# A change to a kernel

A Trainium2 kernel in Tile for eight cores. Each change is traced through the code before it is run; then its result is given, and at the end why.

## The inputs

From the reference program:

~~~python
D_MODEL = 1024
BATCH = 1
SEQ = 512
DEPTH = 1
D_MIX = D_MODEL
D_HG = D_MIX // 2
HG_HEAD_DIM = 128
HG_HEADS = D_HG // HG_HEAD_DIM
D_RG = D_MIX - D_HG
RG_BLOCKS = 8
RG_BLOCK_DIM = D_RG // RG_BLOCKS
RG_CONV_W = 4
RG_CONV_LEFT = RG_CONV_W // 2
RG_C = 8.0
D_FF = 2816
CHUNK = 64
EPS = 1e-6
N_MOD = 9
IN_COLS = 5 * D_HG + 2 * D_RG
kernel_name = "hymba_hgrn2_rglru_macaron_adaln"
~~~

The reference program's inputs, by name, type and shape, before any split over the cores:

~~~text
x: bfloat16 [1, 512, 1024]
c: bfloat16 [1, 1024]
w_ada: bfloat16 [1, 1024, 9216]
b_ada: bfloat16 [1, 9216]
ffn1_norm: bfloat16 [1, 1024]
ffn1_w1: bfloat16 [1, 1024, 2816]
ffn1_w3: bfloat16 [1, 1024, 2816]
ffn1_w2: bfloat16 [1, 2816, 1024]
mix_norm: bfloat16 [1, 1024]
w_in: bfloat16 [1, 1024, 3584]
hg_lb_fwd: bfloat16 [2, 512]
hg_lb_bwd: bfloat16 [2, 512]
hg_out_norm: bfloat16 [1, 128]
rg_conv_w: bfloat16 [1, 4, 512]
rg_conv_b: bfloat16 [1, 512]
rg_wa_fwd: bfloat16 [1, 8, 64, 64]
rg_ba_fwd: bfloat16 [1, 512]
rg_wx_fwd: bfloat16 [1, 8, 64, 64]
rg_bx_fwd: bfloat16 [1, 512]
rg_lam_fwd: bfloat16 [1, 512]
rg_wa_bwd: bfloat16 [1, 8, 64, 64]
rg_ba_bwd: bfloat16 [1, 512]
rg_wx_bwd: bfloat16 [1, 8, 64, 64]
rg_bx_bwd: bfloat16 [1, 512]
rg_lam_bwd: bfloat16 [1, 512]
w_out: bfloat16 [1, 1024, 1024]
ffn2_norm: bfloat16 [1, 1024]
ffn2_w1: bfloat16 [1, 1024, 2816]
ffn2_w3: bfloat16 [1, 1024, 2816]
ffn2_w2: bfloat16 [1, 2816, 1024]
final_norm: bfloat16 [1024]
~~~

## The kernel

This version passes the check below.

~~~python
import numpy as np
import ml_dtypes
from concourse import mybir
import concourse.bass as bass
F32 = mybir.dt.float32
BF = mybir.dt.bfloat16
U8 = mybir.dt.uint8
AF = mybir.ActivationFunctionType
OP = mybir.AluOpType
ET = mybir.EngineType
G8 = [list(range(8))]
EPS = 1e-6
W8 = ("core_a", "core_b", "hbm")
NPBF = ml_dtypes.bfloat16
LV = 7
LNEXP = "natural_log_exp_and_others"
EXPTH = "exp_and_others"
SILUSET = "silu_and_others"
def input_shard_spec():
    s = {
        "ffn1_w1": (None, None, W8), "ffn1_w3": (None, None, W8), "ffn1_w2": (None, W8, None),
        "ffn2_w1": (None, None, W8), "ffn2_w3": (None, None, W8), "ffn2_w2": (None, W8, None),
        "rg_conv_w": (None, None, W8), "rg_conv_b": (None, W8),
    }
    for d in ("fwd", "bwd"):
        s["rg_wa_" + d] = (None, W8, None, None)
        s["rg_wx_" + d] = (None, W8, None, None)
        s["rg_ba_" + d] = (None, W8)
        s["rg_bx_" + d] = (None, W8)
        s["rg_lam_" + d] = (None, W8)
    return s
def _tables():
    i = np.arange(128)
    u, t = i[:, None], i[None, :]
    X = u ^ t
    fl, ms = [], []
    s64, t64 = (i % 64)[:, None], np.arange(64)[None, :]
    X64 = s64 ^ t64
    for d in (0, 1):
        le = (u <= t) if d == 0 else (u >= t)
        cols = []
        for lv in range(LV):
            m = 1 << lv
            bit = ((t & m) != 0) ^ bool(d)
            cols.append((X < m) & (le == bit))
        cols.append(le)
        cols.append(~le)
        e = np.arange(64)
        for a in (0, 1):
            pl = np.zeros((128, 128), np.float32)
            pl[e + 64 * a, e + 64 * d] = 0.5
            cols.append(pl)
        cols.append((i // 64 == 1 - d)[:, None])
        fl.append(np.concatenate([c.astype(np.float32) for c in cols], 1))
        mk = [X64 == 0]
        for lv in range(LV - 1):
            m = 1 << lv
            strict = (s64 < t64) if d == 0 else (s64 > t64)
            mk.append((X64 >= m) & (X64 < 2 * m) & strict)
        mk.append(np.broadcast_to((i < 64)[:, None] if d == 0 else (i >= 64)[:, None], (128, 64)))
        ms.append(np.concatenate([c.astype(np.uint8) for c in mk], 1))
    return np.stack(fl).astype(NPBF), np.stack(ms)
def _static():
    i = np.arange(128)
    ident = (i[:, None] == i[None, :]).astype(np.float32)
    dup = ((i[:, None] % 64) == (i[None, :] % 64)).astype(np.float32)
    return np.concatenate([ident, dup, np.ones((128, 128), np.float32)], 1).astype(NPBF)
def kernel(tc, ins, outs):
    with tc.manual_schedule(engines={ET.Activation, ET.PE, ET.DVE, ET.SP, ET.Pool}):
        _body(tc, ins, outs)
def _body(tc, ins, outs):
    nc = tc.nc
    V, S, P, T, Q = nc.vector, nc.scalar, nc.gpsimd, nc.tensor, nc.sync
    out = outs[0]
    tabs_np, mask_np = _tables()
    ntab = tabs_np.shape[2]
    tabs_d = nc.inline_tensor(tabs_np, name="tabs")
    mask_d = nc.inline_tensor(mask_np, name="msk")
    stat_d = nc.inline_tensor(_static(), name="stat")
    with (
        tc.sbuf_pool(name="sb", bufs=1) as sb,
        tc.sbuf_pool(name="wk", bufs=2) as wk,
        tc.psum_pool(name="psp", bufs=3) as psp,
        tc.psum_pool(name="pse", bufs=2) as pse,
        tc.psum_pool(name="pss", bufs=2) as pss_,
        tc.psum_pool(name="ps1", bufs=1) as ps1,
    ):
        ring = [0]
        def psum(name="p", dt=F32, shape=(128, 512), pool=None):
            if pool is None:
                pool = (psp, pse, pss_, psp, pse, pss_, psp)[ring[0] % 7]
                ring[0] += 1
            return pool.tile(list(shape), dt, name=name, tag="p")
        def warm(n, rhs, pool=None):
            d = psum("pw", pool=pool) if pool else ps1.tile([128, 512], F32, name="po")
            for _ in range(n):
                T.matmul(d[:], lhsT=rhs[:, 0:128], rhs=rhs, start=True, stop=True)
        kp = lambda ap: ap.rearrange("(k p) c -> p k c", p=128)
        rows = lambda ap: ap.rearrange("(j p) -> j p", p=128)
        zer = sb.tile([128, 512], BF, name="zer")
        st1 = sb.tile([32, 128], BF, name="st1")
        st2 = sb.tile([64, 128], BF, name="st2")
        V.memset(st1[:], 0.0)
        V.memset(zer[:], 0.0)
        V.memset(st2[:], 0.0)
        stat = sb.tile([128, 384], BF, name="stat")
        ident, dup, ones = stat[:, 0:128], stat[:, 128:256], stat[:, 256:384]
        x_sb = sb.tile([128, 4, 1024], BF, name="x_sb", tag="hev2")
        for j in range(4):
            Q.dma_start(out=x_sb[:, j, :], in_=ins["x"][0, j * 128:(j + 1) * 128, :])
        S.dma_start(out=stat[:], in_=stat_d[:, :])
        S.dma_start(out=st1[0:8, :], in_=rows(ins["c"][0]))
        S.dma_start(out=st1[8:16, :], in_=rows(ins["ffn1_norm"][0]))
        pid = Q.partition_id()
        head = pid // 2
        dr = pid % 2
        Q.dma_start(out=st1[16:18, :], in_=rows(ins["b_ada"][0, bass.ds(pid * 256, 256)]))
        wadaA = sb.tile([128, 8, 256], BF, name="wadaA")
        Q.dma_start(out=wadaA[:], in_=kp(ins["w_ada"][0])[:, :, bass.ds(pid * 256, 256)])
        xo = sb.tile([64, 1024], BF, name="xo")
        w1, w3, w2 = [None, None], [None, None], [None, None]
        def load_ffn(n, gate=None):
            f = "ffn%d_" % (n + 1)
            w1[n] = sb.tile([128, 8, 352], BF, name=f + "w1", tag="w1")
            w3[n] = sb.tile([128, 8, 352], BF, name=f + "w3", tag="w3")
            w2[n] = sb.tile([128, 3, 1024], BF, name=f + "w2", tag="w2")
            if gate is not None:
                for w in (w1[n], w3[n], w2[n]):
                    V.tensor_copy(w[0:1, 0, 0:1], gate)
            r1, r3 = kp(ins[f + "w1"][0]), kp(ins[f + "w3"][0])
            for k in (slice(0, 4), slice(4, 8)):
                if n == 0 and k.start:
                    yield
                Q.dma_start(out=w1[n][:, k, :], in_=r1[:, k, :])
                Q.dma_start(out=w3[n][:, k, :], in_=r3[:, k, :])
            Q.dma_start(out=w2[n][:, 0:2, :], in_=kp(ins[f + "w2"][0, 0:256]))
            Q.dma_start(out=w2[n][0:96, 2, :], in_=ins[f + "w2"][0, 256:352])
        loads1 = load_ffn(0)
        next(loads1)
        Q.dma_start(out=st2[0:7, :], in_=rows(ins["b_ada"][0, bass.ds(pid * 896 + 2048, 896)]))
        Q.dma_start(out=st2[33:35, :], in_=ins["hg_lb_fwd"][:, bass.ds(head * 128, 128)])
        Q.dma_start(out=st2[35:37, :], in_=ins["hg_lb_bwd"][:, bass.ds(head * 128, 128)])
        gates = [(P if j == 2 or i == 0 and j == 1 else Q, st2[37 + j:38 + j, 64 * i:64 * i + 64], ins["rg_%s_%s" % (nm, d)][0:1, :])
                 for i, d in enumerate(("fwd", "bwd")) for j, nm in enumerate(("ba", "bx", "lam"))]
        for eng, o, i in gates:
            if eng is Q:
                Q.dma_start(out=o, in_=i)
        pool_small = [(o, i) for eng, o, i in gates if eng is P]
        mhalf = sb.tile([128, 2], F32, name="mhalf")
        epst = sb.tile([128, 2], F32, name="epst")
        P.memset(mhalf[:, 0:1], -0.5)
        P.memset(mhalf[:, 1:2], -1.0)
        P.memset(epst[:, 0:1], EPS)
        P.memset(epst[:, 1:2], 1e-18)
        P.dma_start(out=st2[8:16, :], in_=rows(ins["mix_norm"][0]))
        P.dma_start(out=st2[16:24, :], in_=rows(ins["ffn2_norm"][0]))
        P.dma_start(out=st2[24:32, :], in_=rows(ins["final_norm"]))
        P.dma_start(out=st2[32:33, :], in_=ins["hg_out_norm"][0:1, :])
        for a in (0, 64):
            P.dma_start(out=st2[40:44, a:a + 64], in_=ins["rg_conv_w"][0])
            P.dma_start(out=st2[44:45, a:a + 64], in_=ins["rg_conv_b"][0:1, :])
        def mods_mm(w, ntile, name):
            pm = psum("pm" + name)
            for j in range(ntile):
                for k in range(8):
                    T.matmul(pm[:, j:j + 1], lhsT=w[:, k, j * 128:(j + 1) * 128], rhs=cs[:, k:k + 1],
                             start=(k == 0), stop=(k == 7))
            return pm
        def mods_send(pm, ntile, bias, name):
            mine = sb.tile([128, ntile], F32, name="mm" + name)
            V.tensor_tensor(mine[:], pm[:, 0:ntile], bias, OP.add)
            ev = sb.tile([128, 8, ntile], F32, name="me" + name)
            with tc.collective(replica_groups=G8, shared_outs=[ev[:]], sems=1, stream="m" + name) as cc:
                inc = cc.remote_dma_broadcast_einops(ev[:], mine[:], remote_sem=cc.sems[0], repeat="R p f -> S p R f")
                cc.wait_inc(cc.sems[0], inc, acquire=[ev[:]])
            return mine, ev[:].rearrange("p r j -> p (r j)")
        ssq = sb.tile([128, 4], F32, name="ssq")
        mse = sb.tile([128, 4], F32, name="mse")
        rst = sb.tile([128, 4], F32, name="rst")
        xT = sb.tile([128, 8, 512], BF, name="xT", tag="fe")
        def square(j):
            scr = wk.tile([128, 1024], BF, name="scr")
            xj = x_sb[:, j, :]
            if j != 1:
                S.activation(scr[:], xj, AF.Square, accum_out=ssq[:, j:j + 1])
            else:
                V.scalar_tensor_tensor(scr[:], xj, 1.0, xj, OP.mult, OP.mult, accum_out=ssq[:, j:j + 1])
        def rstd(j):
            V.tensor_scalar(mse[:, j:j + 1], ssq[:, j:j + 1], 1.0 / 1024, EPS, OP.mult, OP.add)
            P.tensor_tensor(rst[:, j:j + 1], mse[:, j:j + 1], mhalf[:, 0:1], OP.pow)
            if j != 1:
                o, i = pool_small.pop()
                P.dma_start(out=o, in_=i)
        def scale(j):
            xj = x_sb[:, j, :]
            V.tensor_scalar(xj, xj, rst[:, j:j + 1], None, OP.mult)
        def turn(j):
            pt = psum("pt%d" % j, BF, (128, 8, 128))
            for k in range(8):
                T.transpose(pt[:, k, :], x_sb[:, j, k * 128:(k + 1) * 128], ident)
            return pt
        def place(j, pt, a, b, eng):
            eng(xT[:, a:b, j * 128:(j + 1) * 128], pt[:, a:b, :])
        S.preload_act_table_set(SILUSET)
        warm(8, zer[:])
        square(0)
        rstd(0)
        square(1)
        p1 = psum("pst1", BF, (128, 32))
        T.transpose(p1[:], st1[:], ident[0:32, 0:32])
        rstd(1)
        scale(0)
        v1 = sb.tile([128, 18], F32, name="v1")
        V.tensor_copy(v1[:], p1[:, 0:18])
        cs = sb.tile([128, 8], BF, name="cs")
        square(2)
        S.activation(cs[:], v1[:, 0:8], AF.Silu)
        square(3)
        rstd(2)
        scale(1)
        pt0 = turn(0)
        pt1 = turn(1)
        place(0, pt0, 0, 8, S.copy)
        scale(2)
        rstd(3)
        place(1, pt1, 0, 8, V.tensor_copy)
        scale(3)
        pt2 = turn(2)
        warm(1, zer[:])
        pm = mods_mm(wadaA, 2, "a")
        place(2, pt2, 0, 8, S.copy)
        mineA, evA = mods_send(pm, 2, v1[:, 16:18], "a")
        pt3 = turn(3)
        warm(2, zer[:])
        V.tensor_copy(w1[0][0:1, 4, 0:1], mineA[0:1, 0:1])
        V.tensor_copy(w3[0][0:1, 4, 0:1], mineA[0:1, 0:1])
        place(3, pt3, 0, 8, V.tensor_copy)
        ga1 = sb.tile([128, 8], F32, name="ga1")
        V.scalar_tensor_tensor(ga1[:], evA[:, 8:16], 1.0, v1[:, 8:16], OP.add, OP.mult)
        wa = sb.tile([128, 128], BF, name="wa")
        wx = sb.tile([128, 128], BF, name="wx")
        rxp = sb.tile([128, 516], BF, name="rxp")
        V0 = sb.tile([128, 4, 128], BF, name="V0")
        V1 = sb.tile([128, 4, 128], BF, name="V1")
        f3 = sb.tile([128, 3, 512], BF, name="f3")
        Sin = sb.tile([128, 4, 128], BF, name="Sin")
        for t in (wa, wx, rxp, V0, V1, Sin):
            P.memset(t[:], 0.0)
        P.memset(f3[:, 1, :], 1.0)
        vdr = V.partition_id() % 2
        pdr = P.partition_id() % 2
        for _ in loads1:
            pass
        Q.dma_start(out=xo[:], in_=ins["x"][0, bass.ds(pid * 64, 64), :])
        wadaB = sb.tile([128, 8, 896], BF, name="wadaB", tag="wbig")
        Q.dma_start(out=wadaB[:], in_=kp(ins["w_ada"][0])[:, :, bass.ds(pid * 896 + 2048, 896)])
        win = sb.tile([128, 8, 512], BF, name="win")
        wg = sb.tile([128, 8, 512], BF, name="wg")
        winr = kp(ins["w_in"][0])
        Q.dma_start(out=win[:, :, 128:256], in_=winr[:, :, bass.ds(dr * 512 + head * 128 + 512, 128)])
        Q.dma_start(out=win[:, :, bass.ds(dr * 64 + 384, 64)], in_=winr[:, :, bass.ds(pid * 64 + 3072, 64)])
        Q.dma_start(out=win[:, :, bass.ds(448 - dr * 64, 64)], in_=winr[:, :, bass.ds(pid * 64 + 2560, 64)])
        Q.dma_start(out=win[:, :, 0:128], in_=winr[:, :, bass.ds(head * 128, 128)])
        tabs = sb.tile([128, ntab], BF, name="tabs")
        Q.dma_start(out=tabs[:], in_=tabs_d.rearrange("d p c -> p d c")[:, bass.ds(dr, 1), :].rearrange("p d c -> p (d c)"))
        msk = sb.tile([128, 8, 64], U8, name="msk")
        Q.dma_start(out=msk[:].rearrange("p l t -> p (l t)"), in_=mask_d.rearrange("d p c -> p d c")[:, bass.ds(dr, 1), :].rearrange("p d c -> p (d c)"))
        for tl, nm in ((wa, "wa"), (wx, "wx")):
            Q.dma_start(out=tl[0:64, 0:64], in_=ins["rg_%s_fwd" % nm][0, 0])
            Q.dma_start(out=tl[64:128, 64:128], in_=ins["rg_%s_bwd" % nm][0, 0])
        Q.dma_start(out=win[:, :, 256:384], in_=winr[:, :, bass.ds(head * 128 + 1536, 128)])
        h1 = sb.tile([128, 8, 512], BF, name="h1", tag="hev")
        for k in range(8):
            if k % 3 == 1:
                S.activation(h1[:, k, :], xT[:, k, :], AF.Identity, scale=ga1[:, k:k + 1], bias=evA[:, k:k + 1])
            else:
                V.tensor_scalar(h1[:, k, :], xT[:, k, :], ga1[:, k:k + 1], evA[:, k:k + 1], OP.mult, OP.add)
        MT = [(0, 128), (128, 128), (256, 96)]
        FORD = [0, 4, 1, 5, 2, 6, 3, 7]
        PC = [(0, 2), (2, 4), (4, 6), (6, 7), (7, 8)]
        def ffn_up(n, rhs, ksplit, mid=None, late=None, after=None):
            hid = sb.tile([128, 3, 512], BF, name="hid%d" % n, tag="hid")
            acc = [(psum("pa"), psum("pb")) for _ in MT]
            def mm(mi, which, k):
                m0, mw = MT[mi]
                w = (w1, w3)[which][n]
                T.matmul(acc[mi][which][0:mw, :], lhsT=w[:, k, m0:m0 + mw], rhs=rhs(k), start=(k == 0), stop=(k == 7))
            for k in range(ksplit):
                for mi in range(3):
                    for which in range(2):
                        mm(mi, which, k)
                if k == 1 and after:
                    after()
            for mi, (m0, mw) in enumerate(MT):
                for which in range(2):
                    for k in range(ksplit, 8):
                        mm(mi, which, k)
                pa, pb = acc[mi]
                sl = wk.tile([128, 512], BF, name="sl")
                if late is None:
                    S.activation(sl[0:mw], pa[0:mw, :], AF.Silu)
                    V.tensor_tensor(hid[0:mw, mi, :], sl[0:mw], pb[0:mw, :], OP.mult)
                else:
                    rsb, bias = late
                    za = wk.tile([128, 512], F32, name="za")
                    V.tensor_tensor(za[0:mw], pa[0:mw, :], rsb[0:mw], OP.mult)
                    S.activation(sl[0:mw], za[0:mw], AF.Silu, bias=bias[0:mw, mi:mi + 1])
                    zb = wk.tile([128, 512], BF, name="zb")
                    V.tensor_tensor(zb[0:mw], pb[0:mw, :], rsb[0:mw], OP.mult)
                    V.scalar_tensor_tensor(hid[0:mw, mi, :], zb[0:mw], bias[0:mw, 3 + mi:4 + mi], sl[0:mw], OP.add, OP.mult)
                if mi == 1 and mid is not None:
                    mid()
            return hid
        def residual(xold, sums, gate, ga, name, send, lag=2, last=False, filler=None, defer=None, sel=slice):
            xnew = sb.tile([128, 8, 64], F32, name="x" + name, tag="xres" + name[-1])
            xg = sb.tile([128, 8, 64], BF, name="xg" + name, tag="xg")
            sq = wk.tile([128, 8, 2, 64] if last else [128, 8, 64], BF, name="sq%d" % last)
            pss = ps1.tile([128, 1 if last else 64], F32, name="po")
            def ss(a, b):
                for d in range(a, b):
                    if last:
                        T.matmul(pss[:], lhsT=sq[:, d].rearrange("p e t -> p (e t)"), rhs=ones[:, 0:1],
                                 start=(d == 0), stop=(d == 7))
                    else:
                        T.matmul(pss[:], lhsT=ones, rhs=sq[:, d, :], start=(d == 0), stop=(d == 7))
            def turn_out(c):
                pt = psum("pfin", BF, (128, 128))
                for h in range(2):
                    T.transpose(pt[h * 64:h * 64 + 64, :], xg[:, c + 4 * h, :], ident)
                S.copy(fin[:, c * 128:c * 128 + 128], pt[:])
                send(c)
            if last:
                fin = send.fin
            late = []
            for a, b, pr in sums:
                if len(late) >= lag:
                    ss(*late.pop(0))
                late.append((a, b))
                ds = sel(a, b)
                if gate is None:
                    V.tensor_tensor(xnew[:, ds, :], pr[:].rearrange("p (d t) -> p d t", t=64), xold[:, ds, :], OP.add)
                else:
                    for d in range(a, b):
                        V.scalar_tensor_tensor(xnew[:, d, :], pr[:, (d - a) * 64:(d - a + 1) * 64], gate[:, d:d + 1],
                                               xold[:, d, :], OP.mult, OP.add)
                xin = xnew[:, ds, :]
                if last:
                    xin = xin.unsqueeze(2).broadcast_to([128, b - a, 2, 64])
                S.activation(sq[:, a:b], xin, AF.Square)
                V.tensor_tensor(xg[:, ds, :], xnew[:, ds, :], ga[:, ds].unsqueeze(2).broadcast_to([128, b - a, 64]), OP.mult)
                if not last:
                    send(xg, a, b)
            n = 1 if last else 64
            def end():
                if filler:
                    filler[1]()
                if last:
                    turn_out(0)
                for ab in late:
                    ss(*ab)
                r = norm(n)
                return r
            rr = None if last else sb.tile([128, 1, 64], BF, name="rr" + name)
            def norm(n):
                ms = wk.tile([128, n], F32, name="ms%d" % n)
                S.activation(ms[:], pss[:], AF.Ln, scale=1.0 / 1024, bias=epst[:, 0:1])
                if last:
                    rs = sb.tile([128, 1], F32, name="rs" + name)
                    S.activation(rs[:], ms[:], AF.Exp, scale=-0.5)
                    for c in range(1, 4):
                        turn_out(c)
                    return rs
                S.activation(rr[:, 0, :], ms[:], AF.Exp, scale=-0.5)
                send(rr, None, None)
                if filler:
                    filler[2]()
                return xnew, xg, rr
            if defer is not None:
                defer.append(end)
                return xnew, xg, rr
            return end()
        class Gather:
            def __init__(self, name, pieces, tag):
                self.ev = sb.tile([128, 8, 8, 64], BF, name="hev" + name, tag=tag)
                self.er = sb.tile([128, 1, 8, 64], BF, name="her" + name)
                self.pieces, self.incs = pieces, []
                self.outs = [self.ev[:], self.er[:]]
                self.n = len(pieces) + 1
            def start(self, cc, sems):
                self.cc, self.sems = cc, sems
            def send(self, t, a, b):
                dst = self.er[:] if a is None else self.ev[:, a:b]
                src = t[:] if a is None else t[:, a:b, :]
                inc = self.cc.remote_dma_broadcast_einops(dst, src, remote_sem=self.sems[len(self.incs)],
                                                          repeat="R p d t -> S p d R t")
                self.incs.append((inc, dst))
            @property
            def hv(self):
                return self.ev[:].rearrange("p d r t -> p d (r t)")
            def finish(self, part=slice(None)):
                for s_, (inc, dst) in list(zip(self.sems, self.incs))[part]:
                    self.cc.wait_inc(s_, inc, acquire=[dst])
                f = lambda ap: ap.rearrange("p d r t -> p d (r t)")
                return f(self.ev[:]), f(self.er[:])
        def ffn_out(n, hid, xold, gate, ga, name, before=None, filler=None, gat=None):
            if before:
                before()
            rcv = [sb.tile([128, 8, b - a, 64], BF, name="yrcv%d%d" % (n, a), tag="yrcv%d" % a) for a, b in PC]
            snd = [sb.tile([128, b - a, 512], BF, name="ysnd%d%d" % (n, a), tag="ysnd%d" % a) for a, b in PC]
            order = range(8) if gat else FORD
            sel = slice if gat else lambda a, b: slice(FORD[a], FORD[b - 1] + 1, 4 if b > a + 1 else 1)
            if gat is None:
                fin = sb.tile([128, 512], BF, name="fin")
                fe = sb.tile([128, 8, 512], BF, name="fe", tag="fe")
                fr = sb.tile([128, 8, 1], F32, name="fr")
            more = gat.outs if gat else [fe[:], fr[:]]
            nmore = gat.n if gat else 5
            with tc.collective(replica_groups=G8, shared_outs=[r[:] for r in rcv] + more, sems=len(PC) + nmore, stream="y") as cc:
                incs = []
                pys = {}
                if gat:
                    gat.start(cc, cc.sems[len(PC):])
                def mm(dt, k):
                    if dt not in pys:
                        pys[dt] = psum("py")
                    mw = MT[k][1]
                    T.matmul(pys[dt][:], lhsT=w2[n][0:mw, k, dt * 128:(dt + 1) * 128], rhs=hid[0:mw, k, :],
                             start=(k == 0), stop=(k == 2))
                for dt in order[0:3]:
                    mm(dt, 0)
                    mm(dt, 1)
                for q, (a, b) in enumerate(PC):
                    for i in range(a, b):
                        dt = order[i]
                        for k in range(2 if i < 3 else 0, 3):
                            mm(dt, k)
                        py, to, sc_ = pys[dt], snd[q][:, i - a, :], gate[:, dt:dt + 1]
                        if i in (2, 4, 6, 7):
                            S.activation(to, py[:], AF.Copy, scale=sc_)
                        else:
                            V.tensor_scalar(to, py[:], sc_, None, OP.mult)
                    incs.append(cc.remote_dma_broadcast_einops(rcv[q][:], snd[q][:], remote_sem=cc.sems[q],
                                                               rearrange="R p d (S t) -> S p R d t"))
                for q in range(len(PC)):
                    cc.wait_inc(cc.sems[q], incs[q], acquire=[rcv[q][:]])
                def sums():
                    for q, (a, b) in enumerate(PC):
                        pr = psum("pr", F32, (128, (b - a) * 64), pool=pss_ if gat else None)
                        if gat and q >= 2:
                            filler[0](q - 2)
                        for r in range(8):
                            T.matmul(pr[:], lhsT=ident, rhs=rcv[q][:, r].rearrange("p d t -> p (d t)"), start=(r == 0), stop=(r == 7))
                        yield a, b, pr
                if gat:
                    xnew, xg, rr = residual(xold, sums(), None, ga, name, gat.send, filler=filler)
                    return (xnew, xg, rr) + gat.finish(slice(1, None))
                sems, fincs = cc.sems[len(PC):], []
                def fsend(c):
                    cs_ = slice(c * 128, c * 128 + 128)
                    fincs.append((cc.remote_dma_broadcast_einops(fe[:, :, cs_], fin[:, cs_], remote_sem=sems[len(fincs)],
                                                                 repeat="R p f -> S p R f"), fe[:, :, cs_]))
                fsend.fin = fin
                rs = residual(xold, sums(), None, ga, name, fsend, lag=3, last=True, sel=sel)
                fincs.append((cc.remote_dma_broadcast_einops(fr[:], rs[:], remote_sem=sems[4], repeat="R p f -> S p R f"), fr[:]))
                for s_, (inc, dst) in zip(sems, fincs):
                    cc.wait_inc(s_, inc, acquire=[dst])
                return fe, fr
        v2 = sb.tile([128, 45], F32, name="v2")
        xcur = sb.tile([128, 8, 64], F32, name="x0T", tag="xres0")
        hb = sb.tile([128, 2], F32, name="hb")
        gnh = sb.tile([128, 1], F32, name="gnh")
        lbd = sb.tile([128, 2], F32, name="lbd")
        cdiag = sb.tile([128, 4, 128], BF, name="cdiag")
        tb = lambda i, n=1: tabs[:, i * 128:(i + n) * 128]
        def mid():
            p2 = psum("pst2", BF, (128, 64))
            T.transpose(p2[:], st2[:], ident[0:64, 0:64])
            V.tensor_copy(v2[:], p2[:, 0:45])
            pxo = psum("pxo", BF, (128, 512))
            for k in range(8):
                T.transpose(pxo[:, k * 64:(k + 1) * 64], xo[:, k * 128:(k + 1) * 128], ident[0:64, 0:64])
            V.tensor_copy(xcur[:].rearrange("p d t -> p (d t)"), pxo[:])
            V.tensor_scalar(hb[:], v2[:, 37:39], 0.5, None, OP.mult)
            V.tensor_scalar(gnh[:], v2[:, 32:33], 0.5, None, OP.mult)
            V.tensor_tensor(lbd[:], v2[:, 33:36:2], v2[:, 34:37:2], OP.subtract)
        hid = ffn_up(0, lambda k: h1[:, k, :], 4, mid)
        pm = mods_mm(wadaB, 7, "b")
        _, evB = mods_send(pm, 7, v2[:, 0:7], "b")
        nlam = sb.tile([128, 1], F32, name="nlam")
        S.activation(nlam[:], v2[:, 39:40], AF.Softplus, scale=-1.0)
        S.preload_act_table_set(LNEXP)
        lbe_ = sb.tile([128, 2], F32, name="lbe_")
        S.activation(lbe_[:], lbd[:], AF.Exp)
        lbs = sb.tile([128, 2], F32, name="lbs")
        lb = sb.tile([128, 1], F32, name="lb")
        c2 = sb.tile([128, 2], F32, name="c2")
        nc4 = sb.tile([128, 1], F32, name="nc4")
        hsn = sb.tile([128, 2], F32, name="hsn")
        gm = sb.tile([128, 4, 8], F32, name="gm")
        rxm = sb.tile([128, 1], F32, name="rxm")
        cwm = sb.tile([128, 4], F32, name="cwm")
        def before_sums():
            V.tensor_scalar(gm[:, 3, :], evB[:, 0:8], 0.5, None, OP.mult)
            V.scalar_tensor_tensor(gm[:, 0, :], evB[:, 16:24], 1.0, v2[:, 8:16], OP.add, OP.mult)
            V.tensor_copy(sh23[:, 0, :], evB[:, 8:16])
        def params():
            V.tensor_scalar(lbe_[:], lbe_[:], 1.0, None, OP.add)
            V.reciprocal(lbs[:], lbe_[:])
            V.tensor_copy(lb[:], lbs[:, bass.ds(vdr, 1)])
            V.tensor_scalar(c2[:, 0:1], lb[:], -0.5, 0.5, OP.mult, OP.add)
            V.tensor_scalar(c2[:, 1:2], lb[:], -0.25, 0.25, OP.mult, OP.add)
            V.tensor_scalar(nc4[:], lb[:], 0.25, -0.25, OP.mult, OP.add)
            V.tensor_copy(rxm[:], tabs[:, 1408:1409])
            V.tensor_scalar(cwm[:], v2[:, 40:44], rxm[:], None, OP.mult)
            for j in range(4):
                V.tensor_scalar(cdiag[:, j, :], dup, cwm[:, j:j + 1], None, OP.mult)
        def params2():
            V.tensor_scalar(hsn[:, 0:1], nlam[:, 0:1], -4.0, None, OP.mult)
            V.tensor_scalar(hsn[:, 1:2], nlam[:, 0:1], 4.0, None, OP.mult)
            V.scalar_tensor_tensor(gm[:, 1, :], evB[:, 40:48], 1.0, v2[:, 16:24], OP.add, OP.mult)
            V.tensor_scalar(gm[:, 2, :], evB[:, 48:56], 0.5, None, OP.mult)
            V.tensor_copy(sh23[:, 1, :], evB[:, 32:40])
        sh23 = sb.tile([128, 2, 8], BF, name="sh23")
        brow = sb.tile([1, 128], BF, name="brow")
        fb = sb.tile([128, 3], F32, name="fb")
        pfb = [None]
        PJ = [("pf", 128), ("prg", 384), ("pq", 0)]
        def shift_mm(i):
            if pfb[0] is None:
                pfb[0] = psum("pfb", F32, (128, 3), pool=pse)
            c0 = PJ[i][1]
            for k in range(8):
                T.matmul(pfb[0][:, i:i + 1], lhsT=win[:, k, c0:c0 + 128], rhs=sh23[:, 0, k:k + 1], start=(k == 0), stop=(k == 7))
        pjs = {}
        def pj(i, k):
            nm, c0 = PJ[i]
            if i not in pjs:
                pjs[i] = psum(nm, pool=psp)
            T.matmul(pjs[i][:], lhsT=win[:, k, c0:c0 + 128], rhs=g2.hv[:, k, :], start=(k == 0), stop=(k == 7))
        def early():
            g2.finish(slice(0, 1))
            for i in range(3):
                pj(i, 0)
        def late_ops():
            V.tensor_scalar(fb[:, 0:1], pfb[0][:, 0:1], 0.5, None, OP.mult)
            V.tensor_copy(fb[:, 1:3], pfb[0][:, 1:3])
            params()
            params2()
        g2 = Gather("2", PC, "hev")
        xcur, xg, rr, hv, er = ffn_out(0, hid, xcur, gm[:, 3, :], gm[:, 0, :], "1", before_sums, (shift_mm, early, late_ops), g2)
        RS = er[:, 0, :]
        SGt = sb.tile([1, 512], BF, name="SGt")
        SG = SGt[:]
        P.tensor_tensor(SG, er[0:1, 0, :], mhalf[0:1, 1:2].broadcast_to([1, 512]), OP.pow)
        S.preload_act_table_set(EXPTH)
        ho = sb.tile([128, 8, 64], BF, name="ho")
        V.tensor_tensor(ho[:], xg[:], rr[:, 0:1, :].broadcast_to([128, 8, 64]), OP.mult)
        V.tensor_tensor(ho[:], ho[:], sh23[:, 0, :].unsqueeze(2).broadcast_to([128, 8, 64]), OP.add)
        wout = sb.tile([128, 8, 1024], BF, name="wout", tag="wbig")
        def proj(c0, name):
            pp = psum(name)
            for k in range(8):
                T.matmul(pp[:], lhsT=win[:, k, c0:c0 + 128], rhs=hv[:, k, :], start=(k == 0), stop=(k == 7))
            return pp
        flat = lambda t: t[:].rearrange("p c v -> p (c v)")
        osnd = [sb.tile([128, 512], BF, name="osnd%d" % i) for i in range(2)]
        rc = [sb.tile([128, 8, 64], BF, name="orcv%d" % i) for i in range(2)]
        g3 = Gather("3", [(0, 2), (2, 4), (4, 6), (6, 8)], "hev2")
        with tc.collective(replica_groups=G8, shared_outs=[r[:] for r in rc] + g3.outs, sems=2 + g3.n, stream="o") as cc:
            incs = {}
            g3.start(cc, cc.sems[2:])
            def send(i):
                incs[i] = cc.remote_dma_broadcast_einops(rc[i][:], osnd[i][:], remote_sem=cc.sems[i],
                                                         rearrange="R p (S t) -> S p R t")
            def expo(lv):
                pe = psum("pe", pool=pse)
                for c in range(4):
                    T.matmul(pe[:, c * 128:(c + 1) * 128], lhsT=lg[:, c, :], rhs=tb(lv), start=True, stop=True)
                E = sb.tile([128, 512], BF, name="E%d" % lv)
                S.activation(E[:], pe[:], AF.Exp)
                return E
            def scores(get_k, get_q, cross):
                pS = psum("pS", F32, (128, 256), pool=pss_)
                for c in range(4):
                    for h in range(2):
                        g = 1 - h if cross else h
                        ks = slice(c * 128 + h * 64, c * 128 + h * 64 + 64)
                        qs = slice(c * 128 + g * 64, c * 128 + g * 64 + 64)
                        T.matmul(pS[h * 64:(h + 1) * 64, c * 64:(c + 1) * 64], lhsT=get_k[:, ks], rhs=get_q[:, qs],
                                 start=True, stop=True)
                return pS
            mb = lambda i: msk[:, i, :].unsqueeze(1).broadcast_to([128, 4, 64])
            p3 = lambda p: p[:].rearrange("p (c t) -> p c t", t=64)
            qk = sb.tile([128, 3, 512], BF, name="qk")
            qT, kT = qk[:, 0, :], qk[:, 1, :]
            A = sb.tile([128, 2, 4, 64], BF, name="A")
            EE, MM, SS = {}, {}, {}
            def mk(lv, eng=V, dr_=None):
                m = 1 << lv
                MM[lv] = sb.tile([128, 512], BF, name="M%d" % lv)
                win2 = lambda t: t[:].rearrange("p a t -> p (a t)")[:, bass.ds((1 - (vdr if dr_ is None else dr_)) * 512, 1024)]
                for h in range(2):
                    v = lambda t: t.rearrange("p (b h i) -> p b h i", h=2, i=m)[:, :, h, :]
                    half = slice(h * 512, (h + 1) * 512)
                    e = EE[lv][:] if lv else win2(f3)[:, half]
                    eng.tensor_tensor(v(MM[lv][:]), v(e), v(win2(qk)[:, half]), OP.mult)
            def sc(lv):
                SS[lv] = scores(MM[lv], MM[lv], lv == 6)
            def put(lv):
                if lv == 6:
                    V.tensor_tensor(A[:, 1], p3(SS[lv]), mb(7), OP.mult)
                else:
                    V.copy_predicated(A[:, 0], mb(lv + 1), p3(SS[lv]))
            for k in range(1, 8):
                pj(0, k)
            for k in range(1, 8):
                pj(1, k)
            for k in range(1, 8):
                pj(2, k)
            pf, prg, pq = pjs[0], pjs[1], pjs[2]
            pbv = psum("pbv", F32, (1, 128), pool=pse)
            for k in range(8):
                T.matmul(pbv[:], lhsT=sh23[:, 0, k:k + 1], rhs=win[:, k, 256:384], start=(k == 0), stop=(k == 7))
            S.copy(brow[:], pbv[:])
            pv = ps1.tile([128, 512], F32, name="po")
            def values(c):
                for k in range(8):
                    T.matmul(pv[:, c * 128:(c + 1) * 128], lhsT=hv[:, k, c * 128:(c + 1) * 128], rhs=win[:, k, 256:384],
                             start=(k == 0), stop=False)
                T.matmul(pv[:, c * 128:(c + 1) * 128], lhsT=SG[:, c * 128:(c + 1) * 128], rhs=brow[:], start=False, stop=True)
            values(0)
            zf = sb.tile([128, 512], F32, name="zf", tag="t1")
            V.tensor_tensor(zf[:], pf[:], RS, OP.mult)
            fth = sb.tile([128, 512], F32, name="fth", tag="t2")
            S.activation(fth[:], zf[:], AF.Tanh, scale=0.5, bias=fb[:, 0:1])
            V.tensor_copy(wg[0:1, 0, 0:1], er[0:1, 0, 0:1])
            V.tensor_copy(wout[0:1, 0, 0:1], er[0:1, 0, 0:1])
            Q.dma_start(out=wg[:], in_=winr[:, :, 2048:2560])
            Q.dma_start(out=wout[:], in_=kp(ins["w_out"][0]))
            for _ in load_ffn(1, gate=er[0:1, 0, 0:1]):
                pass
            S.preload_act_table_set(LNEXP)
            f1 = sb.tile([128, 512], F32, name="f1")
            V.tensor_scalar(f1[:], fth[:], 1.0, 1e-18, OP.add, OP.max)
            lgT = sb.tile([128, 512], BF, name="lgT")
            S.activation(lgT[:], f1[:], AF.Ln, scale=c2[:, 0:1], bias=lb[:])
            S.preload_act_table_set(EXPTH)
            V.tensor_scalar(kT, fth[:], nc4[:], c2[:, 1:2], OP.mult, OP.add)
            V.tensor_tensor(kT, kT, RS, OP.mult)
            P.tensor_scalar(f3[:, 0, :], f1[:], c2[:, 0:1], lb[:], OP.mult, OP.add)
            P.tensor_copy(f3[:, 2, :], f3[:, 0, :])
            zr = sb.tile([128, 512], BF, name="zr")
            V.tensor_tensor(zr[:], prg[:], RS, OP.mult)
            V.tensor_scalar(rxp[:, 2:514], zr[:], fb[:, 1:2], None, OP.add)
            zq = sb.tile([128, 512], BF, name="zq")
            V.tensor_tensor(zq[:], pq[:], RS, OP.mult)
            V.tensor_scalar(zq[:], zq[:], fb[:, 2:3], None, OP.add)
            gx2 = sb.tile([128, 512], F32, name="gx2")
            gx = rxp[:, 2:514]
            P.tensor_tensor(gx2[:], gx, gx, OP.mult)
            P.tensor_scalar(gx2[:], gx2[:], 0.044715, 1.0, OP.mult, OP.add)
            P.tensor_tensor(gx2[:], gx2[:], gx, OP.mult)
            qth = sb.tile([128, 512], BF, name="qth")
            S.activation(qth[:], zq[:], AF.Tanh, scale=0.5)
            plg = psum("plg", BF, (128, 512), pool=psp)
            for j in range(4):
                T.transpose(plg[:, j * 128:(j + 1) * 128], lgT[:, j * 128:(j + 1) * 128], ident)
            lg = sb.tile([128, 4, 128], BF, name="lg")
            V.tensor_copy(flat(lg), plg[:])
            pc = psum("pc", pool=psp)
            for j in range(4):
                T.matmul(pc[:], lhsT=cdiag[:, j, :], rhs=rxp[:, j:j + 512], start=(j == 0), stop=(j == 3))
            xc = sb.tile([128, 512], BF, name="xc")
            V.tensor_scalar(xc[0:64, :], pc[0:64, :], v2[0:64, 44:45], None, OP.add)
            V.tensor_scalar(xc[64:128, ::-1], pc[64:128, :], v2[64:128, 44:45], None, OP.add)
            V.scalar_tensor_tensor(qk[:, 0, :], qth[:], 1.0, zq[:], OP.add, OP.mult)
            EE[6] = expo(6)
            EE[5] = expo(5)
            values(1)
            V.tensor_copy(qk[:, 2, :], qk[:, 0, :])
            mk(0, P, pdr)
            mk(6)
            EE[4] = expo(4)
            EE[3] = expo(3)
            values(2)
            pr_ = psum("pr_", pool=psp)
            T.matmul(pr_[:], lhsT=wa[:], rhs=xc[:], start=True, stop=True)
            pi_ = psum("pi_", pool=psp)
            T.matmul(pi_[:], lhsT=wx[:], rhs=xc[:], start=True, stop=True)
            S0 = scores(kT, qT, False)
            V.tensor_tensor(A[:, 0], p3(S0), mb(0), OP.mult)
            mk(5)
            sc(6)
            values(3)
            put(6)
            mk(4)
            tr = sb.tile([128, 512], F32, name="tr", tag="t2")
            S.activation(tr[:], pr_[:], AF.Tanh, scale=0.5, bias=hb[:, 0:1])
            ti = sb.tile([128, 512], BF, name="ti")
            S.activation(ti[:], pi_[:], AF.Tanh, scale=0.5, bias=hb[:, 1:2])
            ix = sb.tile([128, 512], BF, name="ix")
            P.tensor_scalar(ix[:], ti[:], 1.0, None, OP.add)
            P.tensor_tensor(ix[:], ix[:], xc[:], OP.mult)
            sc(0)
            put(0)
            EE[2] = expo(2)
            sc(5)
            put(5)
            mk(3)
            aa = sb.tile([128, 512], F32, name="aa")
            S.activation(aa[:], tr[:], AF.Exp, scale=hsn[:, 0:1], bias=hsn[:, 0:1])
            a2 = sb.tile([128, 512], F32, name="a2")
            P.tensor_tensor(a2[:], aa[:], aa[:], OP.mult)
            th_ = sb.tile([128, 512], F32, name="th_")
            S.activation(th_[:], tr[:], AF.Tanh, scale=hsn[:, 1:2], bias=hsn[:, 1:2])
            EE[1] = expo(1)
            sc(4)
            put(4)
            mk(2)
            pR = psum("pR", pool=psp)
            T.matmul(pR[:], lhsT=tb(8), rhs=flat(lg), start=True, stop=True)
            eR = sb.tile([128, 512], BF, name="eR")
            S.activation(eR[:], pR[:], AF.Exp)
            EC = expo(7)
            Qh = sb.tile([128, 512], BF, name="Qh")
            P.tensor_tensor(Qh[:], EC[:], qT, OP.mult)
            sc(3)
            put(3)
            mk(1)
            S.copy(V0[0:64].rearrange("p c v -> p (c v)"), pv[0:64, :])
            S.copy(V1[64:128].rearrange("p c v -> p (c v)"), pv[64:128, :])
            pk = psum("pk", BF, (128, 512), pool=psp)
            for j in range(4):
                T.transpose(pk[:, j * 128:(j + 1) * 128], kT[:, j * 128:(j + 1) * 128], ident)
            kh = sb.tile([128, 4, 128], BF, name="kh")
            V.tensor_tensor(flat(kh), eR[:], pk[:], OP.mult)
            sc(2)
            put(2)
            pD = ps1.tile([128, 4], F32, name="po")
            for c in range(4):
                T.matmul(pD[:, c:c + 1], lhsT=lg[:, c, :], rhs=ones[:, 0:1], start=True, stop=True)
            D = sb.tile([128, 4], F32, name="D")
            S.activation(D[:], pD[:], AF.Exp)
            gth = sb.tile([128, 512], F32, name="gth", tag="t1")
            S.activation(gth[:], gx2[:], AF.Tanh, scale=0.7978845608028654)
            gel = sb.tile([128, 512], BF, name="gel")
            P.tensor_scalar(gth[:], gth[:], 1.0, None, OP.add)
            P.tensor_tensor(gel[:], gth[:], gx, OP.mult)
            pU = psum("pU", pool=psp)
            for c in range(4):
                T.matmul(pU[:, c * 128:(c + 1) * 128], lhsT=kh[:, c, :], rhs=V0[:, c, :], start=True, stop=False)
                T.matmul(pU[:, c * 128:(c + 1) * 128], lhsT=kh[:, c, :], rhs=V1[:, c, :], start=False, stop=True)
            pU3 = pU[:].rearrange("p (c v) -> p c v", v=128)
            phys = [vdr * (3 - 2 * i) + i for i in range(4)]
            Sst = sb.tile([128, 3, 128], F32, name="Sst")
            sc(1)
            put(1)
            V.scalar_tensor_tensor(a2[:], a2[:], 1.0, th_[:], OP.add, OP.mult)
            V.tensor_copy(Sst[:, 0:1, :], pU3[:, bass.ds(phys[0], 1), :])
            for i in range(1, 4):
                V.tensor_copy(Sin[:, bass.ds(phys[i], 1), :], Sst[:, i - 1:i, :])
                if i < 3:
                    V.scalar_tensor_tensor(Sst[:, i, :], Sst[:, i - 1, :], D[:, bass.ds(phys[i], 1)],
                                           pU3[:, bass.ds(phys[i], 1), :].rearrange("p c v -> p (c v)"), OP.mult, OP.add)
            pgo = psum("pgo", F32, (128, 256), pool=psp)
            for h in range(4):
                for k in range(8):
                    T.matmul(pgo[:, h * 64:(h + 1) * 64], lhsT=wg[:, k, h * 128:(h + 1) * 128], rhs=ho[:, k, :],
                             start=(k == 0), stop=(k == 7))
            gth2 = sb.tile([128, 256], F32, name="gth2")
            S.activation(gth2[:], pgo[:], AF.Tanh, scale=0.5)
            S.preload_act_table_set(LNEXP)
            S.activation(a2[:], a2[:], AF.Ln, scale=0.25, bias=epst[:, 1:2])
            sq_ = sb.tile([128, 512], BF, name="sq_")
            S.activation(sq_[:], a2[:], AF.Exp, scale=0.5)
            po = ps1.tile([128, 512], F32, name="po")
            for c in range(4):
                c0 = c * 128
                t0, t1 = slice(c0, c0 + 64), slice(c0 + 64, c0 + 128)
                T.matmul(po[:, c0:c0 + 128], lhsT=Sin[:, c, :], rhs=Qh[:, c0:c0 + 128], start=True, stop=False)
                T.matmul(po[:, t0], lhsT=V0[:, c, :], rhs=A[:, 0, c, :], start=False, stop=False)
                T.matmul(po[:, t0], lhsT=V1[:, c, :], rhs=A[:, 1, c, :], start=False, stop=False)
                T.matmul(po[:, t1], lhsT=V1[:, c, :], rhs=A[:, 0, c, :], start=False, stop=False)
                T.matmul(po[:, t1], lhsT=V0[:, c, :], rhs=A[:, 1, c, :], start=False, stop=True)
            V.tensor_copy(osnd[0][:], po[:])
            send(0)
            pb3 = psum("pb3", F32, (128, 6), pool=pse)
            for w in range(2):
                for mi, (m0, mw) in enumerate(MT):
                    for k in range(8):
                        T.matmul(pb3[0:mw, w * 3 + mi:w * 3 + mi + 1], lhsT=(w1, w3)[w][1][:, k, m0:m0 + mw], rhs=sh23[:, 1, k:k + 1],
                                 start=(k == 0), stop=(k == 7))
            sg = sb.tile([128, 4, 64], F32, name="sg")
            V.scalar_tensor_tensor(sg[:].rearrange("p h t -> p (h t)"), gth2[:], 1.0, pgo[:], OP.add, OP.mult)
            V.tensor_scalar(sg[:], sg[:], gnh[:], None, OP.mult)
            uu = sb.tile([128, 512], BF, name="uu")
            V.tensor_tensor(uu[:], sq_[:], ix[:], OP.mult)
            hh = sb.tile([128, 512], BF, name="hh")
            V.tensor_tensor_scan(hh[:], aa[:], uu[:], 0.0, OP.mult, OP.add)
            ph = psum("ph", pool=psp)
            T.matmul(ph[:], lhsT=tb(9), rhs=hh[:], start=True, stop=False)
            T.matmul(ph[:], lhsT=tb(10), rhs=hh[:, ::-1], start=False, stop=True)
            r5 = [r[:].rearrange("p (h e) t -> p h e t", e=2) for r in rc]
            om = sb.tile([128, 2, 4, 64], BF, name="om")
            cc.wait_inc(cc.sems[0], incs[0], acquire=[rc[0][:]])
            V.tensor_tensor(om[:, 0], r5[0][:, :, 0, :], r5[0][:, :, 1, :], OP.add)
            so = sb.tile([128, 4, 64], BF, name="so")
            S.activation(so[:], om[:, 0], AF.Square)
            V.tensor_tensor(osnd[1][:], gel[:], ph[:], OP.mult)
            send(1)
            V.tensor_tensor(sg[:], sg[:], om[:, 0], OP.mult)
            pso = psum("pso", F32, (128, 256), pool=psp)
            T.matmul(pso[:], lhsT=ones, rhs=so[:].rearrange("p h t -> p (h t)"), start=True, stop=True)
            mo = sb.tile([128, 256], F32, name="mo")
            S.activation(mo[:], pso[:], AF.Ln, scale=1.0 / 128, bias=epst[:, 0:1])
            ro = sb.tile([128, 256], F32, name="ro")
            S.activation(ro[:], mo[:], AF.Exp, scale=-0.5)
            og = sb.tile([128, 4, 64], BF, name="og")
            V.tensor_tensor(og[:], sg[:], ro[:].rearrange("p (h t) -> p h t", t=64), OP.mult)
            b3 = sb.tile([128, 6], F32, name="b3")
            V.memset(b3[:], 0.0)
            for w in range(2):
                V.tensor_copy(b3[:, w * 3:w * 3 + 2], pb3[:, w * 3:w * 3 + 2])
                V.tensor_copy(b3[0:96, w * 3 + 2:w * 3 + 3], pb3[0:96, w * 3 + 2:w * 3 + 3])
            cc.wait_inc(cc.sems[1], incs[1], acquire=[rc[1][:]])
            V.tensor_tensor(om[:, 1], r5[1][:, :, 0, :], r5[1][:, :, 1, :], OP.add)
            pyo = [psum("pyo", F32, (128, 128)) for _ in range(4)]
            for py in pyo:
                T.matmul(py[:], lhsT=zer[:, 0:128], rhs=zer[:, 0:128], start=True, stop=False)
            def wo(dt, half):
                for k in range(half * 4, half * 4 + 4):
                    r_ = og[:, k, :] if k < 4 else om[:, 1, k - 4, :]
                    T.matmul(pyo[dt // 2][:, dt % 2 * 64:dt % 2 * 64 + 64], lhsT=wout[:, k, dt * 128:(dt + 1) * 128], rhs=r_,
                             start=False, stop=(dt % 2 == 1 and half == 1 and k == 7))
            for dt in range(8):
                wo(dt, 0)
            after = []
            def mix_sums():
                for q in range(4):
                    wo(2 * q, 1)
                    wo(2 * q + 1, 1)
                    yield 2 * q, 2 * q + 2, pyo[q]
            xcur, _, _ = residual(xcur, mix_sums(), evB[:, 24:32], gm[:, 1, :], "2", g3.send, lag=5, defer=after)
            warm(5, zer[:], psp)
            hv3, _ = g3.finish(slice(0, 4))
            def rest():
                after[0]()
                S.preload_act_table_set(SILUSET)
                g3.finish(slice(4, 5))
            hid2 = ffn_up(1, lambda k: hv3[:, k, :], 4, late=(g3.er[:, 0].rearrange("p r t -> p (r t)"), b3), after=rest)
        S.preload_act_table_set(LNEXP)
        fe, fr = ffn_out(1, hid2, xcur, gm[:, 2, :], v2[:, 24:32], "3")
        ov = out[0].rearrange("(r t) (h f) -> h t r f", t=64, h=2)
        for r0, r1 in ((0, 1), (1, 3), (3, 5), (5, 8)):
            for r in range(r0, r1):
                V.tensor_scalar(fe[:, r, :], fe[:, r, :], fr[:, r, :], None, OP.mult)
            Q.dma_start(out=ov[0][:, r0:r1, :], in_=fe[0:64, r0:r1, :])
            S.dma_start(out=ov[1][:, r0:r1, :], in_=fe[64:128, r0:r1, :])
~~~

## The check

Each version is built for the chip and then run in the instruction-level simulator with its race detector on. The run must end, and the outputs must be finite and agree with the reference within bounds. A version can fail by a data race, a semaphore race, a deadlock, NaN or inf, wrong values, a read of memory that it has not written, or a refusal by the build. The simulator fills memory that was never written with NaN and refuses most reads of bytes that still belong to an earlier tile. Tile gives a tile its slot at its first write; tiles of one tag take their slots in the order in which the code first writes them, while other ready work may be reordered; a deadlock over slots is found when the kernel is built.

## Change 1, to the kernel above

~~~diff
--- before.py
+++ after.py
@@ -146,10 +146,9 @@
             if eng is Q:
                 Q.dma_start(out=o, in_=i)
         pool_small = [(o, i) for eng, o, i in gates if eng is P]
-        mhalf = sb.tile([128, 2], F32, name="mhalf")
+        mhalf = sb.tile([128, 1], F32, name="mhalf")
         epst = sb.tile([128, 2], F32, name="epst")
-        P.memset(mhalf[:, 0:1], -0.5)
-        P.memset(mhalf[:, 1:2], -1.0)
+        P.memset(mhalf[:], -0.5)
         P.memset(epst[:, 0:1], EPS)
         P.memset(epst[:, 1:2], 1e-18)
         P.dma_start(out=st2[8:16, :], in_=rows(ins["mix_norm"][0]))
@@ -551,7 +550,6 @@
         RS = er[:, 0, :]
         SGt = sb.tile([1, 512], BF, name="SGt")
         SG = SGt[:]
-        P.tensor_tensor(SG, er[0:1, 0, :], mhalf[0:1, 1:2].broadcast_to([1, 512]), OP.pow)
         S.preload_act_table_set(EXPTH)
         ho = sb.tile([128, 8, 64], BF, name="ho")
         V.tensor_tensor(ho[:], xg[:], rr[:, 0:1, :].broadcast_to([128, 8, 64]), OP.mult)
@@ -621,18 +619,20 @@
             pbv = psum("pbv", F32, (1, 128), pool=pse)
             for k in range(8):
                 T.matmul(pbv[:], lhsT=sh23[:, 0, k:k + 1], rhs=win[:, k, 256:384], start=(k == 0), stop=(k == 7))
-            S.copy(brow[:], pbv[:])
             pv = ps1.tile([128, 512], F32, name="po")
             def values(c):
                 for k in range(8):
                     T.matmul(pv[:, c * 128:(c + 1) * 128], lhsT=hv[:, k, c * 128:(c + 1) * 128], rhs=win[:, k, 256:384],
                              start=(k == 0), stop=False)
                 T.matmul(pv[:, c * 128:(c + 1) * 128], lhsT=SG[:, c * 128:(c + 1) * 128], rhs=brow[:], start=False, stop=True)
-            values(0)
             zf = sb.tile([128, 512], F32, name="zf", tag="t1")
             V.tensor_tensor(zf[:], pf[:], RS, OP.mult)
             fth = sb.tile([128, 512], F32, name="fth", tag="t2")
             S.activation(fth[:], zf[:], AF.Tanh, scale=0.5, bias=fb[:, 0:1])
+            S.copy(brow[:], pbv[:])
+            with nc.allow_low_precision(reason="operand of a bf16 matmul"):
+                V.reciprocal(SG, er[0:1, 0, :])
+            values(0)
             V.tensor_copy(wg[0:1, 0, 0:1], er[0:1, 0, 0:1])
             V.tensor_copy(wout[0:1, 0, 0:1], er[0:1, 0, 0:1])
             Q.dma_start(out=wg[:], in_=winr[:, :, 2048:2560])
~~~

### Trace

1. The diff, hunk by hunk.
 - Hunk 1: `mhalf` shrinks from [128, 2] to [128, 1]; the two column memsets become `P.memset(mhalf[:], -0.5)`.
 - Hunk 2: the Pool `pow` that wrote `SG` (SBUF [1, 512] bf16) is removed.
 - Hunk 3: `S.copy(brow[:], pbv[:])` and `values(0)` move below the `fth` activation; `V.reciprocal(SG, er[0:1, 0, :])` is added under `allow_low_precision`. Tags touched: `po` in ps1, `p` in pse; no semaphore is named.

2. Who still reads column 1 of `mhalf`? `rstd` uses `mhalf[:, 0:1]` only, in `P.tensor_tensor(rst[:, j:j + 1], mse[:, j:j + 1], mhalf[:, 0:1], OP.pow)`. The only user of `mhalf[:, 1:2]` was the removed pow. Column 0 is still -0.5, written on Pool before the first pow. Nothing reads past the width.

3. Does the reciprocal give the old value? Old: er^(-1), with er the gathered bf16 `rr`, exp(-0.5 ln(mean+eps)), positive and finite. New: 1/er. Both store into bf16, so any difference is at most around a rounding. `SG` times `brow` adds the shift divided by the rstd, to be multiplied by rstd later; the meaning is the same.

4. Is the operand legal? Output `SGt[:]` is [1, 512] bf16 in SBUF; input `er[0:1, 0, :]` is one partition by 512, where `er` is `p d (r t)` of a [128,1,8,64] tile. Shapes are equal at [1, 512], both start at partition 0, and there is a single tensor input. The kernel already calls `V.reciprocal(lbs[:], lbe_[:])` in F32. A bf16 output could meet a precision check of the builder; the line is inside `nc.allow_low_precision(reason=...)`. The Trainium skill states that VectorE computes in FP32 internally and converts stream elements, so bf16 in and out is an ordinary use. The name `nc` is bound by `nc = tc.nc`, and nothing in `_body` rebinds it; `nc4` is another name.

5. Is `er` landed before the reciprocal? `gat.finish(slice(1, None))` waits on sems for pieces 1 to 4 and for `er`, with `acquire=[dst]`, before `ffn_out` returns. The earlier VectorE line `V.tensor_tensor(zf[:], pf[:], RS, OP.mult)` reads the same tile. The acquisition precedes both.

6. Who writes `SG` before the matmul reads it? `values(0)` now follows the reciprocal in code order, and its last matmul has `lhsT=SG[:, 0:128]`. `values(1..3)` are later. Tile tracks the VectorE write against the TensorE read. `brow` likewise is written by ScalarE before `values(0)`.

7. Can the manual order on the queues make a cycle? PE: pj matmuls for 0, 1, 2, then `pbv`, then `values(0)`. V: `zf` needs `pf`, then the reciprocal needs `er`, both earlier. S: `fth` needs `zf` and `fb`, then `brow` needs `pbv`. `zf` needs no value produced by `values(0)`; `values(0)` needs `brow`, which sits behind `fth`, behind `zf`, behind `pf`. All edges point backward in code. PE's next work after `values(0)` is `plg`, which needs `lgT`, later than all of these. No cycle.

8. Do PSUM slots change? `pv` is the single `po` slot; its first write is now later in text, but no other `po` tile is written between its tile() and `values(0)`: the previous holder is the `pss` of `residual`, whose reader is the `Ln`, and the next is `pD`, after both `S.copy(V0...)`/`V1` reads. `pbv` in pse holds its slot until `brow`; pse has two. The next pse tiles are the `pe` of `expo(6)` and of `expo(5)`, after `brow` in code. `pfb`, also in pse, is read by `late_ops` earlier. Pool order is unaltered: psp and pss first writes keep their sequence.

9. Does `S.copy` meet a table trouble after moving? It sits after Tanh under EXPTH and before the LNEXP preload. The Trainium skill says copy is a filler function in every set, so the move needs no other table.

10. Is accumulation disturbed in `pv`? Each `values(c)` opens with start on k=0 and stops with the SG matmul before the next c begins, so groups stay sequential in the bank. Column blocks already finished keep their data when bits are cleared. `T.matmul` of the other kinds goes to different tiles between, as before.

11. Does dropping the Pool op remove a needed wait? Pool's next `P.` line is `P.tensor_scalar(f3[:, 0, :], f1[:], ...)`, with its own dependencies on `f1`, `c2` and `lb`. `er`'s slot has its own name and is not reused, so no release hung on Pool. `SGt` is bufs=1, written once.

12. Weighing: the riskiest new access is the bf16 reciprocal on one partition, closed by the `allow_low_precision` wrapper and the preceding `finish` acquire. The forecast is that the version builds and agrees with the reference.

Verdict before the run: it passes the check (chance of passing: 93 in 100).

### Result

The version passed the check.

## Why change 1 passed

A near version read memory that it had not written, or went out of bounds:

~~~text
concourse.bass_interp.WorkerFailure: Worker process crashed during simulation: 1 (exit code 1), 3 (exit code 1), 4 (exit code 1), 5 (exit code 1), 6 (exit code 1), 7 (exit code 1), 8 (exit code 1)
Worker 1 raised RuntimeError: Attempt to read data for sbuf tensor SGt_698 (id: 86) accessed memory that's uninitialized
(The other workers' errors are in this exception's `raised`, and on stderr.)
~~~

From that version to this one:

~~~diff
--- before.py
+++ after.py
@@ -631,7 +631,7 @@
             S.activation(fth[:], zf[:], AF.Tanh, scale=0.5, bias=fb[:, 0:1])
             S.copy(brow[:], pbv[:])
-            values(0)
             with nc.allow_low_precision(reason="operand of a bf16 matmul"):
                 V.reciprocal(SG, er[0:1, 0, :])
+            values(0)
             V.tensor_copy(wg[0:1, 0, 0:1], er[0:1, 0, 0:1])
             V.tensor_copy(wout[0:1, 0, 0:1], er[0:1, 0, 0:1])
~~~

The easiest place to break was the order of `SG`'s new writer and its first reader. The change removes the Pool `pow` that filled `SG` before the mixing section and puts `V.reciprocal(SG, er[0:1, 0, :])` in the middle of the mixing section. The first reader is the last matmul of `values(0)`, with `lhsT=SG[:, c * 128:(c + 1) * 128]`. Here `values(0)` stands after the reciprocal, so Tile sees a write followed by a read and makes TensorE wait for VectorE.

The near version differs only in that `values(0)` stood above the reciprocal. Tile takes its dependencies from traced order, so that matmul had no earlier write to wait for, and the simulator reported `sbuf tensor SGt_698` as "uninitialized". The rule comes from the code's order and the message.

The other conditions hold. `er` is in the `acquire` list of `gat.finish(slice(1, None))`, so VectorE's read waits for the gathered count. The bf16 result sits under `allow_low_precision`. `brow` is copied before `values(0)`, and its chain `pf`, `zf`, `fth` needs nothing from `values(0)`, so the manual order closes no cycle. The `pow` with -1 and the reciprocal compute the same quantity.

On a chip. No chip run of this version is shown, and a pass in the simulator leaves that open.

The trace in hindsight. The forecast was right. Step 6 decided it: `SG` is written by VectorE before `values(0)` reads it. False in step 5: `gat.finish(slice(1, None))` does not itself wait before `ffn_out` returns; it declares the counts, and this core's later reads and writes of the acquired tiles wait for them, which still covers the reciprocal's read of `er`. The other steps hold; "Pool order is unaltered" in step 8 speaks of the slots of the PSUM pools, and step 11 covers the `pow` that Pool loses. The pass settles step 4's doubt, whether the builder takes the bf16 reciprocal, and step 7's, whether the moved copy closes a cycle. The near run confirms step 6: with the two lines exchanged, `SGt_698` is read unwritten.

To carry over. When a change moves a tile's only writer to another engine and place, find the first read in code order, here inside a helper called later, and check that the new write stands above that call.
